# A change to a kernel

A Trainium2 kernel in Tile. Each change is traced through the code before it is run; then its result is given, and at the end why.

## The inputs

From the reference program:

~~~python
D_MODEL = 1024
BATCH = 1
SEQ = 256
DEPTH = 2
D_FF = 2816
DEEPNORM_ALPHA = (2.0 * DEPTH) ** 0.25
DEEPNORM_BETA = (8.0 * DEPTH) ** -0.25
LN_EPS = 1e-5
RMS_EPS = 1e-6
CONV_K = 4
GDN_QK_HEADS = 4
GDN_V_HEADS = 8
GDN_DK = 128
GDN_DV = 128
GDN_CHUNK = 64
GDN_QK_W = GDN_QK_HEADS * GDN_DK
GDN_V_W = GDN_V_HEADS * GDN_DV
GDN_CONV_DIM = 2 * GDN_QK_W + GDN_V_W
SSD_D_INNER = D_MODEL
SSD_HEADDIM = 64
SSD_HEADS = SSD_D_INNER // SSD_HEADDIM
SSD_GROUPS = 2
SSD_STATE = 128
SSD_CHUNK = 128
SSD_CONV_DIM = SSD_D_INNER + 2 * SSD_GROUPS * SSD_STATE
HYB_IN = GDN_CONV_DIM + GDN_V_W + 2 * GDN_V_HEADS + SSD_D_INNER + SSD_CONV_DIM + SSD_HEADS
HYB_OUT = GDN_V_W + SSD_D_INNER
NSA_HEADS = 16
NSA_GROUPS = 2
NSA_DK = 64
NSA_DV = 64
ROPE_DIM = NSA_DK // 4
ROPE_THETA = 500000.0
CMP_LEN = 32
CMP_STRIDE = 16
CMP_HIDDEN = 256
SEL_LEN = 64
SEL_TOPK = 8
SEL_LOCAL = 2
FORCE_SCORE = 1e4
WINDOW = 512
Q_BLOCK = 128
kernel_name = 'hybrid_gdn_ssd_nsa_macaron_deepnorm'
~~~

The reference program's inputs, by name, type and shape:

~~~text
x: float32 [1, 256, 1024]
positions: int32 [1, 256]
ln_g: float32 [2, 3, 1024]
ln_b: float32 [2, 3, 1024]
ffn_w_in: float32 [2, 2, 1024, 5632]
ffn_w_out: float32 [2, 2, 2816, 1024]
hyb_w_in: float32 [1, 1024, 5664]
gdn_conv_w: float32 [1, 4, 2048]
gdn_a_log: float32 [1, 8]
gdn_dt_bias: float32 [1, 8]
gdn_norm_w: float32 [1, 128]
ssd_conv_w: float32 [1, 4, 1536]
ssd_conv_b: float32 [1, 1536]
ssd_a_log: float32 [1, 16]
ssd_dt_bias: float32 [1, 16]
ssd_d: float32 [1, 16]
ssd_norm_w: float32 [1, 1024]
hyb_w_out: float32 [1, 2048, 1024]
nsa_w_in: float32 [1, 1024, 1840]
nsa_cmp_pos: float32 [1, 2, 32, 64]
nsa_cmp_w1: float32 [1, 2, 2048, 256]
nsa_cmp_w2: float32 [1, 2, 256, 64]
nsa_w_out: float32 [1, 1024, 1024]
~~~

## The kernel

This version passes the check below. Parts that the changes do not touch are left out, as marked.

~~~python
import math
from contextlib import ExitStack
import numpy as np
import concourse.bass as bass
import concourse.tile as tile
from concourse import mybir
F32 = mybir.dt.float32
F32R = mybir.dt.float32r
I32 = mybir.dt.int32
AF = mybir.ActivationFunctionType
OP = mybir.AluOpType
AX = mybir.AxisListType.X
AX2 = mybir.AxisListType.XY
PSUM = bass.MemoryType.PSUM
P = 128
# ... lines 16 to 27 left out
QUOTAS = {"M": None, "D": None, "F": None, "S": (8, 8), "Z": (4, 4), "L": (4, 4), "G": (6, 6), "X": None, "Y": None, "P": (5, 5), "Q": (5, 5), "W": (14, 28)}
KEPT = ("L", "G", "F", "X", "Y")
# ... lines 30 to 51 left out
def H3(t, h):
    return t.rearrange("p (h t) -> p h t", h=h)
# ... lines 54 to 70 left out
        return V(self, (), 0, self.shape[0], np.arange(n, dtype=np.int32).reshape(self.shape[1:]), self.dtype)
class V:
# ... lines 73 to 85 left out
    def rearrange(self, pat, **sizes):
        def toks(s):
            out, cur = [], None
            for w in s.replace("(", " ( ").replace(")", " ) ").split():
                if w == "(":
                    cur = []
                elif w == ")":
                    out.append(cur)
                    cur = None
                elif cur is None:
                    out.append([w])
                else:
                    cur.append(w)
            return out
        left, right = (toks(s) for s in pat.split("->"))
        assert left[0] == right[0] and len(left[0]) == 1
        dims = {}
        for grp, n in zip(left[1:], self.ids.shape, strict=True):
            known = 1
            free = None
            for w in grp:
                if w in sizes:
                    dims[w] = sizes[w]
                    known *= sizes[w]
                else:
                    assert free is None
                    free = w
            if free is not None:
                dims[free] = n // known
        names = [w for g in left[1:] for w in g]
        x = self.ids.reshape([dims[w] for w in names])
        x = x.transpose([names.index(w) for g in right[1:] for w in g])
        shape = []
        for g in right[1:]:
            n = 1
            for w in g:
                n *= dims[w]
            shape.append(n)
        return self._new(("re", pat, sizes), x.reshape(shape))
    def to_broadcast(self, shape):
        return self._new(("bc", list(shape)), np.broadcast_to(self.ids, shape[1:]))
# ... lines 127 to 130 left out
    def real(self):
        x = self.t.real
        for s in self.chain:
# ... lines 134 to 137 left out
            elif s[0] == "bc":
                x = x.to_broadcast(s[1])
# ... lines 140 to 147 left out
class Plan:
# ... lines 149 to 155 left out
    def __init__(self):
        self.ops = []
        self.tiles = []
        self.base = 0
# ... lines 160 to 167 left out
    def add(self, eng, fn, args, kw, alts=None):
        op = Op()
        op.eng, op.fn, op.args, op.kw, op.idx = eng, fn, args, kw, len(self.ops)
        op.prio = op.idx + self.base
# ... lines 172 to 220 left out
    def price(self, op, eng, fn, args, kw):
# ... lines 222 to 245 left out
        ptr = sum(isinstance(kw.get(k), V) for k in ("scale", "bias"))
# ... lines 247 to 254 left out
            if fn in ("tensor_copy", "tensor_scalar") and not any(ps(a) for a in src) and not ps(args[0]):
                c = N / (1.92 if N > 256 else 0.96) + 68
            elif fn == "reciprocal":
                c = N * 4 / 0.96 + 68
            elif fn == "memset":
                c = N / 0.96 + 20
            else:
                c = N / 0.96 + 67
            if fn == "scalar_tensor_tensor":
                c += 62 * isinstance(args[2], V)
            elif fn == "tensor_scalar":
                c += 62 * sum(isinstance(a, V) for a in args[2:4])
            if N > 128 and args[0].p1 - args[0].p0 <= 64:
                c += 95 if fn == "tensor_tensor" else 50 if args[0].shape[-1] < 64 else 0
            elif N > 128 and fn == "tensor_tensor" and args[0].shape[-1] < 16 and len(args[0].shape) > 3:
                c += 130
            return c
        if args[-1] is OP.pow:
            return 830.0 + 130.0 * N
        return max(250.0, {"tensor_tensor": N * 2.1 + 150, "memset": N * .83 + 36,
                           "affine_select": N * .9 + 180}.get(fn, N * 1.7 + 480))
    def latency(self, op, eng, to):
        late = eng == "tensor" and not op.quad and op.args[1].dtype != F32R and op.args[2].ids.size <= P
        return self.LAT[eng][to] + (self.LATE if late and to != "tensor" else 0.0)
    @staticmethod
    def quadrant(op):
        l, r = op.args[1:3]
        return l.p1 - l.p0 <= 64 or (op.fn != "transpose" and l.dtype != F32R and l.ids.size <= 64)
    @staticmethod
    def port(eng, fn, args):
        if eng == "gpsimd":
            return fn in ("tensor_tensor", "tensor_copy", "affine_select") and args[-1] is not OP.pow
        if eng != "vector":
            return False
        sb = [isinstance(a, V) and a.t.space == "SB" for a in args]
        if fn == "tensor_tensor":
            return sb[1] and sb[2]
        if fn == "scalar_tensor_tensor":
# ... lines 293 to 299 stand in the diff
            if op.fn == "dma_start":
                a = op.args[0] if isinstance(op.args[0], V) else op.args[1]
                op.nbytes = (a.p1 - a.p0) * a.ids.size * 4
            op.ndep = len(op.deps)
            op.ready = 0.0
            for d in op.deps:
                ops[d].succ.append(op)
            op.quad = op.eng == "tensor" and self.quadrant(op)
            op.port = self.port(op.eng, op.fn, op.args)
            op.banks = [] if op.eng == "tensor" else [t for t in op.tiles if t.space == bass.MemoryType.PSUM]
            op.words = 4 if op.eng == "tensor" and op.fn == "matmul" and op.args[1].dtype != F32R else 2
            op.dense = op.eng == "tensor" and op.args[1].dtype == F32R and op.args[2].ids.size >= 256
            op.table = self.TABLES.get(getattr(op.args[2], "name", str(op.args[2])) if op.fn == "activation" else "")
        queues = {}
        for t in sorted((t for t in self.tiles if t.order is not None), key=lambda t: t.order):
            queues.setdefault((t.tag, t.stream), []).append(t)
        heads = {k: 0 for k in queues}
        free_slots = {tag: [0.0] * n for tag, n in caps.items()}
        live = {k: 0 for k in queues}
        blocked = {k: {} for k in queues}
        engs = ("tensor", "vector", "scalar", "gpsimd", "sync")
        ready = {e: [] for e in engs}
        free = {e: 0.0 for e in engs}
        table = None
        moved = {}
        partial = False
        port = adds = 0.0
        activity = {}
        granted = []
        recent = []
        issued = [-1e9] * FETCH[0]
        order = []
        left = len(ops)
        def pending_before(tag, stream, idx):
            for k, q in queues.items():
                if k[0] == tag and k[1] != stream and k[1] not in KEPT and heads[k] < len(q) and q[heads[k]].order < idx:
                    return True
            return False
# ... lines 338 to 388 left out
        while left:
            best = None
            for e in engs:
# ... lines 392 to 397 left out
                for op in lst:
# ... lines 399 to 411 left out
                    elif op.port:
                        st = max(st, port - (200.0 if op.fn == "affine_select" else 0.0))
# ... lines 414 to 519 left out
class K:
# ... lines 521 to 531 left out
    def sm(self, shape, name, bufs=1, dtype=F32):
        n = 1
        for s in shape[1:]:
            n *= s
        if self.arena is None or self.arena[1] + n > 1024:
            self.arena = [self.m4(1024, "arena"), 0]
        t, o = self.arena
        self.arena[1] += n
        v = t[:shape[0], o:o + n]
        if dtype != F32:
            v = v.bitcast(dtype)
        if len(shape) > 2:
            names = "abcdef"[:len(shape) - 1]
            v = v.rearrange(f"p ({' '.join(names)}) -> p {' '.join(names)}", **dict(zip(names, shape[1:])))
        return v
# ... lines 547 to 554 left out
    def consts(self):
        nc = self.nc
        self.ones = self.one([P, P], "ones")
        nc.gpsimd.memset(self.ones, 1.0)
        def sel(name, op, cm, cj):
            m = self.one([P, P], name)
            nc.gpsimd.affine_select(m, self.ones, pattern=[[cj, P]], compare_op=op, fill=0.0, base=0,
                                    channel_multiplier=cm)
# ... lines 563 to 566 left out
        self.m_le = sel("m_le", OP.is_ge, -1, 1)
# ... lines 568 to 571 left out
    def copy(self, out, in_):
        self.plan.add("scalar", "activation", (out, in_, AF.Copy), {}, alts=[("vector", "tensor_copy", (out, in_), {})])
    def minus(self, out, in_):
        self.plan.add("scalar", "activation", (out, in_, AF.Copy), dict(scale=-1.0),
                      alts=[("vector", "tensor_scalar", (out, in_, -1.0, None, OP.mult), {})])
    def zero(self, t):
# ... lines 578 to 580 left out
        self.nc.sync.dma_start(H3(t, n), self.zeros[:, None, :].to_broadcast([P, n, P]))
    def split(self, hi, lo, src):
        if self.hard:
            self.nc.scalar.activation(hi, src, AF.Copy)
        else:
            self.copy(hi, src)
# ... lines 587 to 613 left out
    def rows(self, w, f, added=False):
# ... lines 615 to 619 left out
        nc.scalar.activation(lo, raw, AF.Copy, scale=-1.0)
# ... lines 621 to 645 left out
        V = self.nc.vector
# ... lines 647 to 659 left out
    def wide(self, w, n0, forms, gout):
        nc, V = self.nc, self.nc.vector
# ... lines 662 to 706 left out
        nc.scalar.activation(s, s, AF.Silu)
# ... lines 708 to 711 left out
        nc.scalar.activation(t, r, AF.Silu)
# ... lines 713 to 729 left out
    def halves(self, x, b, q):
# ... lines 731 to 735 left out
    def transpose_half(self, x, b, h, q, scale=None, c0=None):
# ... lines 737 to 744 left out
        for ks, hi, lo in self.halves(x, b, q):
            if scale is not None:
                self.plan.add("scalar", "activation", (hi, src[:, ks], AF.Copy), dict(scale=scale),
                              alts=[("vector", "tensor_scalar", (hi, src[:, ks], scale, None, OP.mult), {})])
                nc.vector.scalar_tensor_tensor(lo, src[:, ks], scale, hi.bitcast(F32), OP.mult, OP.subtract)
# ... lines 750 to 802 left out
    def proj_tok(self, x, b, w, ps, halves=False):
        if halves:
# ... lines 805 to 836 left out
        nc, V = self.nc, self.nc.vector
# ... lines 838 to 871 left out
    def scale_h(self, b):
        for c in range(2):
            s = slice(c * 512, (c + 1) * 512)
            self.nc.scalar.activation(self.ah[b][:, s], self.ah[b][:, s], AF.Copy, scale=ALPHA)
# ... lines 876 to 894 left out
    def first_steps(self, x, w_in, gtiles, gts):
# ... lines 896 to 900 left out
        for c0, tag in ((0, "acc"), (DFF, "ps")):
# ... lines 902 to 904 left out
            for n in range(4):
                for ks, hi, lo in self.halves(x, n % 2, n // 2) if c0 == 0 and n % 2 == 0 else []:
                    self.split(hi, lo, x[1][n // 2][:, n % 2, ks])
                w += self.first_weights(raws.pop(0), [slice(0, 1024)] if c0 or n > 1 else [slice(0, 512), slice(512, 1024)])
                for ks, hi, lo in self.halves(x, n % 2, n // 2) if c0 == 0 and n % 2 else []:
# ... lines 910 to 921 left out
        for b in range(2):
            sg = self.plan.tile("cv", [P, 2 * T], F32, "sg")
            nc.scalar.activation(sg, banks[0][b], AF.Silu)
# ... lines 925 to 934 left out
    def ffn(self, l, j, x, then, last=False):
# ... lines 936 to 943 left out
        def gtiles(f):
            if f // 2 not in pairs:
                pairs[f // 2] = self.m4(1024, "g", "G", F32R).rearrange("p (a t) -> p a t", a=4)
# ... lines 947 to 963 left out
        else:
# ... lines 965 to 967 left out
            for b in range(2):
                for s in range(NT):
# ... lines 970 to 972 left out
                    nc.scalar.activation(sg, ps[:, :256], AF.Silu)
# ... lines 974 to 1010 left out
        for s in range(NT, steps):
            wg, wu = (self.col_tiles([w_in[4 * NT + 4 * (s - NT) + 2 * n + e] for e in range(2)]) for n in range(2))
            self.mark = len(self.plan.ops) - 1
            for e in range(2):
# ... lines 1015 to 1017 left out
                nc.scalar.activation(sg, sg, AF.Silu)
# ... lines 1019 to 1026 left out
        for n in range(CH):
            f0 = 2 * steps + 4 * n
            gout = [self.m4(1024, name, "G", F32R).rearrange("p (f t) -> p f t", f=4) for name in ("gh", "gl")]
# ... lines 1030 to 1056 left out
        return t
    def level_masks(self):
        nc = self.nc
        hm = self.sm([P, 2], "hm")
        nc.vector.tensor_reduce(hm, self.ident.rearrange("p (q a c) -> p a q c", a=2, c=16), AX2, OP.add)
        return hm
    def conv_tile(self, ps, cw, off, n, c, bias, dst):
        nc = self.nc
        w = lambda k: cw[:, off + k * n + c:off + k * n + c + 1]
        cv, src = self.pair("cv")
        nc.scalar.activation(src, ps[:, T:], AF.Copy)
        nc.vector.tensor_tensor(src, ps[:, :T], src, OP.add)
        if bias is None:
            nc.scalar.activation(cv, src, AF.Copy, scale=w(3))
        else:
            nc.scalar.activation(cv, src, AF.Identity, scale=w(3), bias=bias)
        for d in (1, 2, 3):
            nc.vector.scalar_tensor_tensor(cv[:, d:], src[:, :T - d], w(3 - d), cv[:, d:], OP.mult, OP.add)
        nc.scalar.activation(dst, cv, AF.Silu)
    def sigmoid(self, dst, src):
        V = self.nc.vector
        V.tensor_scalar(dst, src, -1.0, 87.0, OP.mult, OP.min)
        self.nc.scalar.activation(dst, dst, AF.Exp)
        V.tensor_scalar(dst, dst, 1.0, None, OP.add)
        V.reciprocal(dst, dst)
    def rates(self, pg):
        nc = self.nc
        self.ncs = self.sm([P, 48], "ncs")
        nc.scalar.activation(self.ncs, pg[:, :48], AF.Copy, scale=-1.0)
        pt = self.bank("mp")
        nc.tensor.transpose(pt[:48, :P], self.ncs, self.ident)
        rows = self.sm([48, P], "ncsT")
        self.copy(rows, pt[:48, :P])
        self.caps.setdefault("rows", (1, bass.MemoryType.DRAM))
        self.cum = self.plan.tile("rows", [48, P], F32, "rows", space=bass.MemoryType.DRAM)
        nc.sync.dma_start(self.cum, rows)
    def decays(self, b, h0, dst):
# ... lines 1094 to 1103 stand in the diff
            for c in range(2):
                ps = self.bank("ps")
                self.proj_tok(x, b, ws[c], ps, b + c == 0)
                self.nc.scalar.activation(zs[b][:, c * 512:(c + 1) * 512], ps, AF.Silu)
    def z_gate_steps(self, x, w_in, c0, zs, gated):
        for c in range(2):
            w = self.row_tiles([w_in[c0 + 4 * c + n] for n in range(4)], 2)
            for b in range(2):
                ps = self.bank("ps")
                for k in range(KD):
                    self.mm3(ps, self.xb(x, b, k), w[k], k == 0, k == KD - 1)
                    yield
                z = zs[b][:, c * 512:(c + 1) * 512]
                self.nc.scalar.activation(z, ps, AF.Copy)
                self.nc.scalar.activation(z, z, AF.Silu)
            gated.append(c)
    def hybrid(self, x, then):
        self.arena = None
        nc, i = self.nc, self.i
        V = nc.vector
        w_in, w_col = i['hyb_w_tok'], i['hyb_w_col']
        w_out = i['hyb_w_out'][0].rearrange("(k p) n -> k p n", p=P)
        hm = self.level_masks()
        two = lambda t: t.rearrange("p (h r) -> p h r", r=2)
        cw = self.sm([P, 133], "cw")
        with self.late():
            nc.sync.dma_start(cw, i['hyb_w_cols'])
        dtb = self.row(24, "dtb", [i['gdn_dt_bias'], i['ssd_dt_bias']])
        rate = self.row(24, "rate", [i['gdn_a_log'], i['ssd_a_log']])
        gnw = cw[:, 124:125]
        one_of = self.sm([P, 64], "one_of")
        nc.gpsimd.memset(one_of, 0.0)
        nc.gpsimd.memset(one_of[:, 31:32], 1.0)
        zg, zs = ([self.m4(1024, f"{n}{b}", "Z") for b in range(2)] for n in ("zg", "zs"))
        self.z_gate(x, w_in, 0, zg)
        self.scale_h(0)
        self.scale_h(1)
        wg = self.m4(512, "wg", "W", F32R).rearrange("p (k e n) -> p k e n", e=2, n=32)
# ... lines 1142 to 1149 left out
        self.copy(smT[:64], ps)
# ... lines 1151 to 1153 left out
        sm = self.sm([P, 2, 32], "smg")
# ... lines 1155 to 1157 left out
        with _Gate(self.plan, len(self.plan.ops) - 3):
            nc.scalar.activation(rate, rate, AF.Exp)
        xs = self.sm([P, 2, 24], "xs")
        V.tensor_tensor(xs, sm[:, :, 8:32], dtb[:, None, :].to_broadcast([P, 2, 24]), OP.add)
# ... lines 1162 to 1165 left out
        nc.scalar.activation(t1, t1, AF.Exp, scale=-1.0)
# ... lines 1167 to 1177 left out
        V.scalar_tensor_tensor(g, sp, -1.0, rate[:, None, :].to_broadcast([P, 2, 24]), OP.mult, OP.mult)
        pg = self.bank("mp")
        gf = g.rearrange("p b h -> p (b h)")
        for n, m in enumerate((self.m_le, self.m_gt, self.ones)):
            nc.tensor.matmul(pg[:, n * 48:(n + 1) * 48], m, gf, start=True, stop=True)
        E = self.sm([P, 3, 2, 24], "E")
        nc.scalar.activation(E.rearrange("p a b h -> p (a b h)"), pg[:, :144], AF.Exp)
# ... lines 1185 to 1188 left out
        def gdn_conv(dests, banks=("ps", "ps")):
            for n in range(0, len(dests), 2):
                w = self.col_tiles([w_col[c] for c, _ in dests[n:n + 2]])
                for e in range(2):
                    c, dst = dests[n + e]
                    ps = self.bank(banks[e])
                    yield from self.proj_two_steps(x, w[e], ps)
                    self.conv_tile(ps, cw, 0, 16, c, None, dst)
# ... lines 1197 to 1199 left out
        for n, src in enumerate((kT, qT)):
            sq = H3(self.m4(1024, "sq"), 4)
            nc.scalar.activation(sq, src, AF.Square)
            for h in range(4):
                nc.tensor.matmul(pn[h * 32:(h + 1) * 32], one_of[:, 31 - n:63 - n], sq[:, h, :],
                                 start=n == 0, stop=n == 1, tile_position=(0, h * 32))
        snT = self.sm([P, T], "snT")
        self.copy(snT, pn)
        pn = self.bank("mp")
        for b in range(2):
            nc.tensor.transpose(pn[:, b * P:(b + 1) * P], snT[:, b * P:(b + 1) * P], self.ident)
        ss = self.sm([P, 2, 2, 4], "ss")
        rn = self.sm([P, 2, 2, 4], "rn")
        fl = lambda t: t.rearrange("p a b c -> p (a b c)")
        V.tensor_scalar(ss, pn[:, :T].rearrange("p (b h j) -> p b j h", b=2, h=4)[:, :, :2, :], 1e-6, None, OP.add)
        nc.gpsimd.tensor_tensor(fl(rn), fl(ss), self.mhalf.to_broadcast([P, 16]), OP.pow)
        rkinv = self.sm([P, 2, 4], "rkinv")
        V.tensor_tensor(rkinv, ss[:, :, 0, :], rn[:, :, 0, :], OP.mult)
        rk2 = self.sm([P, 2, 4], "rk2")
        V.tensor_tensor(rk2, rn[:, :, 0, :], rn[:, :, 0, :], OP.mult)
        rq = self.sm([P, 2, 4], "rq")
        V.tensor_scalar(rq, rn[:, :, 1, :], 128.0 ** -0.5, None, OP.mult)
        bp = self.sm([P, 2, 8], "bp")
        for b in range(2):
            V.tensor_tensor(two(bp[:, b, :]), two(beta[:, b, :]), rk2[:, b, :, None].to_broadcast([P, 4, 2]), OP.mult)
        bcT = xT = snw = None
        oT, blk, vts = [None, None], [], [None, None]
        over, turned, gated = [], [], []
        def delta():
            for b in range(2):
                tb = slice(b * P, (b + 1) * P)
                DT = H3(self.m4(1024, f"DT{b}"), 8)
                self.decays(b, 0, DT)
                pk, pq = self.bank("acc"), self.bank("acc")
                for h in range(4):
                    nc.tensor.matmul(pk[:, h * P:(h + 1) * P], kT[:, h, tb], kT[:, h, tb], start=True, stop=True)
                    nc.tensor.matmul(pq[:, h * P:(h + 1) * P], kT[:, h, tb], qT[:, h, tb], start=True, stop=True)
# ... lines 1237 to 1243 stand in the diff
                    V.scalar_tensor_tensor(AT[:, h, :], DT[:, h, :], bp[:, b, h:h + 1], km[:, h // 2, :], OP.mult, OP.mult)
                d4 = DT.rearrange("p (h r) t -> p h r t", r=2)
                V.tensor_tensor(d4, d4, qm[:, :, None, :].to_broadcast([P, 4, 2, P]), OP.mult)
                blk.append(dict(attnT=DT, AT=AT))
            QS = [slice(32 * Q, 32 * Q + 32) for Q in range(4)]
            sw = [self.m4(1024, f"sw{n}") for n in range(2)]
            z5 = lambda t: t.rearrange("p (r a b h) -> p r a b h", r=16, a=2, b=2)
            a4 = lambda t: t.rearrange("p (r a c) -> p r a c", r=16, a=2)
            Z, Zt = sw[0][:, :512], sw[0][:, 512:]
            Ab, W, tmp = (sw[1][:, o:o + 256].rearrange("p (r c) -> p r c", c=16) for o in (512, 768, 0))
            self.zero(W)
            nc.gpsimd.affine_select(W, W, pattern=[[1, 16], [-1, 16]], compare_op=OP.not_equal, fill=1.0, base=0,
                                    channel_multiplier=0)
            for b in range(2):
                yield
                for Q in range(4):
                    self.copy(z5(Z)[QS[Q], :, :, b, :].rearrange("p r a h -> p h a r"),
                              blk[b]['AT'][QS[Q], :, QS[Q]].rearrange("p h (a r) -> p h a r", a=2))
            V.transpose(Zt, Z)
            V.tensor_scalar(Ab, a4(Zt)[:, :, 0, :], hm[:, 0:1], None, OP.mult)
            V.scalar_tensor_tensor(Ab, a4(Zt)[:, :, 1, :], hm[:, 1:2], Ab, OP.mult, OP.add)
            for j in range(15):
                u = tmp[:, j + 1:, :j + 1]
                V.tensor_tensor(u, Ab[:, j + 1:, j, None].to_broadcast([P, 15 - j, j + 1]),
                                W[:, j, None, :j + 1].to_broadcast([P, 15 - j, j + 1]), OP.mult)
                V.tensor_tensor(W[:, j + 1:, :j + 1], W[:, j + 1:, :j + 1], u, OP.subtract)
                if j == ZERO_AT:
                    late = _Gate(self.plan, len(self.plan.ops) - 1)
                yield
            D2, T2, XT = self.m4(1024, "XY", "D"), self.m4(1024, "TT", "D"), H3(self.m4(1024, "XT", "D"), 16)
            Yd, Xd, Tt, T5 = (H3(t[:, o:o + 512], 16) for t in (D2, T2) for o in (0, 512))
            Ys = [H3(self.m4(1024, f"Y{b}", "D"), 8) for b in range(2)]
            with late:
                for t in Ys:
                    self.zero(t)
                nc.gpsimd.memset(Tt[:, :, 16:], 0.0)
                nc.gpsimd.memset(XT[0:32, :8, 32:], 0.0)
# ... lines 1281 to 1284 left out
            self.copy(Yd.rearrange("p k (a r) -> p k a r", a=2), Zt.rearrange("p (r a k) -> p k a r", r=16, a=2))
# ... lines 1286 to 1309 left out
            for u, v in pairs:
                self.copy(T5[v], H3(pT, 16)[v])
            for n, u in ((slice(0, 8), 0), (slice(8, 16), 2)):
                self.copy(XT[QS[u], n, :32], Xd[QS[0], n])
                self.copy(XT[QS[u + 1], n, 32:], Xd[QS[1], n])
# ... lines 1315 to 1324 left out
            for b, Y in enumerate(Ys):
                for u, v in pairs:
                    self.minus(Y[u, :, v], H3(pY, 16)[u, b * 8:b * 8 + 8])
                for q in QS:
                    self.copy(Y[q, :, q], Yd[q, b * 8:b * 8 + 8])
            yield
            U, L = slice(0, 64), slice(64, 128)
            self.copy(Ys[1][U, :, L], Ys[1][L, :, L])
# ... lines 1333 to 1337 left out
            self.copy(XT[L, :8], H3(pT[0], 8)[L])
            self.copy(XT[U, 8:], H3(pT[1], 8)[U])
# ... lines 1340 to 1348 left out
            for n, r in enumerate((kT, qT)):
# ... lines 1350 to 1352 left out
                self.copy(kx[:, n * 512:(n + 1) * 512], pt)
# ... lines 1354 to 1359 left out
            for b, d in enumerate(blk):
# ... lines 1361 to 1378 left out
                for q in range(2):
# ... lines 1380 to 1383 left out
                    if b == 0:
                        V.tensor_tensor(vx[:, q * 4:q * 4 + 4, :], H3(ps, 4),
                                        bk[:, q * 4:q * 4 + 4, None].to_broadcast([P, 4, P]), OP.mult)
                    V.tensor_tensor(vn[:, q * 4:q * 4 + 4, :], H3(ps, 4),
                                    bp[:, b, q * 4:q * 4 + 4, None].to_broadcast([P, 4, P]), OP.mult)
                d['vn'] = vn
            oT[0] = self.new_x()
            for b, d in enumerate(blk):
# ... lines 1392 to 1394 left out
                for q in range(2):
                    qs = slice(q * 4, q * 4 + 4)
                    if b == 1:
# ... lines 1398 to 1402 left out
                        V.tensor_tensor(o[:, qs, :], H3(ps, 4), eg[:, 1, qs, None].to_broadcast([P, 4, P]), OP.mult)
# ... lines 1404 to 1409 left out
                    else:
                        self.copy(o[:, qs, :], H3(ps, 4))
# ... lines 1412 to 1417 left out
                V.tensor_copy(two(rqb), rq[:, b, :, None].to_broadcast([P, 4, 2]))
# ... lines 1419 to 1421 left out
                nc.gpsimd.tensor_tensor(so[:, 3, :], so[:, 2, :], self.mhalf.to_broadcast([P, 8]), OP.pow)
                V.tensor_tensor(so[:, 3, :], so[:, 3, :], rqb, OP.mult)
                of = o.rearrange("p h t -> p (h t)")
                for q in range(2):
                    qs = slice(q * 4, q * 4 + 4)
                    for h in range(q * 4, q * 4 + 4):
                        nc.scalar.activation(o[:, h, :], o[:, h, :], AF.Copy, scale=so[:, 3, h:h + 1])
# ... lines 1429 to 1432 left out
        def space():
# ... lines 1434 to 1436 left out
            for b, d in enumerate(blk):
                tb = slice(b * P, (b + 1) * P)
                vt = H3(self.m4(1024, f"vt{b}"), 8)
                for q in range(2):
# ... lines 1441 to 1444 left out
                    V.tensor_tensor(vt[:, q * 4:q * 4 + 4, :].rearrange("p (h r) t -> p h r t", r=2),
                                    pt.rearrange("p (h r t) -> p h r t", h=2, r=2),
                                    rkinv[:, b, q * 2:q * 2 + 2, None, None].to_broadcast([P, 2, 2, P]), OP.mult)
                vts[b] = vt
            snw = self.m4(1024, "snw", "S")
            with self.late():
                nc.sync.dma_start(snw, i['ssd_norm_w'].partition_broadcast(P).rearrange("p a d -> p (a d)"))
            bcT = H3(self.m4(1024, "bcT", "S"), 4)
            xT = [H3(self.m4(1024, f"xT{n}", "S"), 4) for n in range(2)]
            dests = [(8 + n, bcT[:, n, :]) for n in (0, 2, 1, 3)] + [(n, xT[n // 4][:, n % 4, :]) for n in range(8)]
            for n in range(0, 12, 2):
                for e in range(2):
                    c, dst = dests[n + e]
                    (w,) = self.col_tiles([w_col[16 + c]])
                    ps = self.bank("ps")
                    yield from self.proj_two_steps(x, w, ps)
                    self.conv_tile(ps, cw, 64, 12, c, cw[:, 112 + c:113 + c], dst)
                if n in (6, 10):
                    over.append(n)
        def gate():
            yield from self.z_gate_steps(x, w_in, 8, zs, gated)
        def space2():
            hv = lambda t: t.rearrange("p (h d) -> p h d", d=64)
            oT[1] = self.new_x("Y")
            cbs = []
            for q in range(2):
                while len(over) <= q:
                    yield 'wait'
                cols = slice(q * 512, (q + 1) * 512)
                hs = slice(8 + q * 8, 16 + q * 8)
                xds, ys = (self.m4(1024, f"{n}{q}", "S").rearrange("p (b c) -> p b c", b=2) for n in ("xdt", "y"))
                for b in range(2):
                    tb = slice(b * P, (b + 1) * P)
                    xdt, y = xds[:, b], ys[:, b]
                    yield
                    pt = self.bank("mp")
                    for c in range(4):
                        nc.tensor.transpose(pt[:, c * P:(c + 1) * P], xT[q][:, c, tb], self.ident)
                    V.tensor_tensor(hv(xdt), hv(pt), sp[:, b, hs, None].to_broadcast([P, 8, 64]), OP.mult)
# ... lines 1484 to 1490 stand in the diff
                    G = H3(self.m4(1024, "G", "S"), 8)
                    yield
                    self.decays(b, 8 + q * 8, G)
                    V.tensor_tensor(G, G, cb[:, None, :].to_broadcast([P, 8, P]), OP.mult)
                    yield
                    ps = self.bank("mp")
                    for h in range(8):
                        r = h % 2 * 64
                        nc.tensor.matmul(ps[r:r + 64, h // 2 * P:h // 2 * P + P], xdt[:, h * 64:h * 64 + 64], G[:, h, :],
                                         start=True, stop=True)
                    yT = H3(self.m4(512, "yT", "S"), 4)
                    for c in range(4):
                        V.scalar_tensor_tensor(yT[:, c, :], xT[q][:, c, tb], cw[:, 125 + q * 4 + c:126 + q * 4 + c],
                                               ps[:, c * P:(c + 1) * P], OP.mult, OP.add)
                    if b == 1:
                        yield
                        po = self.bank("mp")
                        nc.tensor.matmul(po, cx, xds[:, 0], start=True, stop=True)
                        V.tensor_tensor(hv(y), hv(po), eg[:, 1, hs, None].to_broadcast([P, 8, 64]), OP.mult)
                    else:
                        V.tensor_tensor(hv(xdt), hv(xdt), ek[:, 0, hs, None].to_broadcast([P, 8, 64]), OP.mult)
                    yield
                    pt = self.bank("mp")
                    for c in range(4):
                        nc.tensor.transpose(pt[:, c * P:(c + 1) * P], yT[:, c, :], self.ident)
                    while len(gated) <= q:
                        yield 'wait'
                    if b == 1:
                        V.tensor_tensor(y, y, pt, OP.add)
                    V.tensor_tensor(y, y if b else pt, zs[b][:, cols], OP.mult)
                    sg = self.sm([P, 3], "sg2", bufs=2)
                    sq = self.m4(512, "ysq", "S")
                    nc.scalar.activation(sq, y, AF.Square, accum_out=sg[:, 0:1])
                    V.tensor_scalar(sg[:, 1:2], sg[:, 0:1], 1.0 / 512, 1e-6, OP.mult, OP.add)
                    nc.gpsimd.tensor_tensor(sg[:, 2:3], sg[:, 1:2], self.mhalf, OP.pow)
                    V.scalar_tensor_tensor(y, y, sg[:, 2:3], snw[:, cols], OP.mult, OP.mult)
                while len(over) < 2:
                    yield 'wait'
                for b in range(2):
                    yield
                    self.transpose_half(oT[1], b, ys[:, b], q, c0=0)
        acc = []
        def out_a():
            while len(turned) < 2:
# ... lines 1535 to 1551 left out
    def rope_tables(self):
        nc, V = self.nc, self.nc.vector
# ... lines 1554 to 1563 left out
        V.tensor_tensor(ang, pf[:, :, None].to_broadcast([P, 2, 8]), frq[:, None, :].to_broadcast([P, 2, 8]), OP.mult)
# ... lines 1565 to 1573 left out
        for n, (q, off) in enumerate(((0.25, math.pi / 2), (0.0, 0.0))):
# ... lines 1575 to 1587 left out
            nc.scalar.activation(o, r, AF.Sin)
# ... lines 1589 to 1591 left out
    def rope(self, x, b, heads):
        c, s = (t[:, b, None, :].to_broadcast([P, heads, 8]) for t in self.cs)
# ... lines 1594 to 1599 left out
        self.tt(f, x1, s, OP.mult)
        self.tt(x1, a, d, OP.subtract)
        self.tt(x2, e, f, OP.add)
    def nsa(self, x, then):
        self.arena = None
        nc, i = self.nc, self.i
        V = nc.vector
        w_in = i['nsa_w_tok']
        BIG = 2.0 ** 100
        pos = self.sm([P, 2, 16], "cpos")
        w2r = self.sm([P, 2, 2, 64], "w2r")
        with self.late():
            nc.sync.dma_start(pos.rearrange("p v i -> p (v i)"), i['nsa_cmp_pos'])
            nc.sync.dma_start(w2r, i['nsa_cmp_w2'][0].rearrange("v (a p) d -> p v a d", p=P))
        w2d = self.sm([P, 2, 2, 64], "w2d")
        for c in range(2):
            nc.gpsimd.tensor_copy(w2d[:, :, c, :], w2r[:, 0])
        self.rope_tables()
        def chunk(r):
            return [w for n, k in enumerate((3, 3, 2)) for w in self.row_tiles([i['nsa_w_kv'][r, n, :, :k * 280]], k)]
        ws = [chunk(r) for r in range(2)]
        ktok = self.m4(1024, "ktok").rearrange("p (b r g c d) -> p b r g c d", b=2, r=2, g=2, c=2)
        vtok = self.m4(512, "vtok").rearrange("p (b r d) -> p b r d", b=2, r=2)
        gat = self.sm([P, 2, 48], "gat")
        def kv(b):
            for r in range(2):
                ps = self.bank("ps")
                yield from self.proj_tok_steps(x, b, ws[r], ps[:, :280])
                nc.scalar.activation(ktok[:, b, r, :, 0, :], H3(ps[:, :128], 2), AF.Copy)
                self.copy(vtok[:, b, r, :], ps[:, 128:256])
                self.copy(gat[:, b, r * 24:(r + 1) * 24], ps[:, 256:280])
        mz = self.m4(T, "mz")
        nc.gpsimd.memset(mz, 0.0)
        nc.gpsimd.affine_select(mz[:, P:], mz[:, P:], pattern=[[-1, P]], compare_op=OP.is_ge, fill=-BIG, base=0,
                                channel_multiplier=1)
        cm = self.sm([P, 2, 2, 15], "cm")
        for b in range(2):
# ... lines 1637 to 1645 stand in the diff
            return m
        b16, b64 = blk("b16", 16), blk("b64", 64)
        i4 = self.sm([P, 32], "i4")
        V.tensor_reduce(i4, self.ident.rearrange("p (n j) -> p j n", j=32), AX, OP.add)
        q = [self.m4(1024, f"q{b}") for b in range(2)]
        qT = [H3(self.m4(1024, f"qT{b}"), 8) for b in range(2)]
        qs = [[H3(self.m4(1024, f"qs{b}{g}", dtype=F32R), 8) for g in range(2)] for b in range(2)]
        def queries(g, w, bs):
            gs = slice(g * 512, (g + 1) * 512)
            for b in bs:
                ps = self.bank("ps")
                for k in range(KD):
                    self.mm3(ps, self.xb(x, b, k), w[k], k == 0, k == KD - 1)
                    yield
                nc.scalar.activation(q[b][:, gs], ps, AF.Copy, scale=0.125)
                yield
                pt = self.bank("mp")
                for c in range(4):
                    nc.tensor.transpose(pt[:, c * P:(c + 1) * P], q[b][:, g * 512 + c * P:g * 512 + (c + 1) * P], self.ident)
                self.copy(qT[b][:, g * 4:g * 4 + 4, :], H3(pt, 4))
                self.rope(H3(q[b][:, gs], 8), b, 8)
                yield
                pt = self.bank("mp")
                for c in range(4):
                    nc.tensor.transpose(pt[:, c * P:(c + 1) * P], q[b][:, g * 512 + c * P:g * 512 + (c + 1) * P], self.ident)
                s = qs[b][g].rearrange("p (c two) t -> p c two t", two=2)
                up, dn = slice(0, 64), slice(64, 128)
                for e, (hi, lo) in enumerate(((up, dn), (dn, up))):
                    src = H3(pt, 4)[hi]
                    self.copy(s[hi, :, e, :], src)
                    V.tensor_tensor(s[lo, :, e, :], src, s[hi, :, e, :].bitcast(F32), OP.subtract)
                done.add(("q", g, b))
        kd = [self.m4(1024, f"kd{n}", dtype=F32R).rearrange("p (g r t) -> p g r t", g=2, r=2) for n in range(2)]
        def keys(b):
            self.rope(ktok[:, b, :, :, 0, :].rearrange("p r g d -> p (r g) d"), b, 4)
            nc.gpsimd.tensor_copy(ktok[:, b, :, :, 1, :], ktok[:, b, :, :, 0, :])
            pt = self.bank("mp")
# ... lines 1683 to 1703 left out
                self.sigmoid(gat[:, b], gat[:, b])
                done.add(("k", b))
                self.scale_h(b)
                yield
            yield from queries(1, self.row_tiles([w_in[4 + n] for n in range(4)], 2), range(2))
        kcb = self.sm([P, 2, 2, 16], "kcb")
        vbd = self.m4(1024, "vbd").rearrange("p (g n d) -> p g n d", g=2, n=8)
        F = self.m4(1024, "F").rearrange("p (v g t) -> p v g t", v=2, g=2)
        X = self.m4(1024, "X").rearrange("p (v k g c) -> p v k g c", v=2, k=16, g=2)
        def compress_in():
            nc.gpsimd.memset(X[:, :, :, :, 15:16], 0.0)
            for v in range(2):
                ps = self.bank("ps")[:, :T]
                yield from self.proj_steps(x, wc[v], ps)
                for g in range(2):
                    src = ps[g * 64:(g + 1) * 64]
                    self.copy(F[0:64, v, g, :], src)
                    self.copy(F[64:128, v, g, 0:255], src[:, 1:256])
                for a in range(2):
                    f = F[:, v, :, 16 * a:16 * a + 240].rearrange("p g (c k two) -> p k g c two", k=8, two=2)[:, :, :, :, 0]
                    V.tensor_tensor(X[:, v, a * 8:(a + 1) * 8, :, :15], f,
                                    pos[:, v, a * 8:(a + 1) * 8, None, None].to_broadcast([P, 8, 2, 15]), OP.add)
            done.add("X")
        def compress():
            yield from wait("X")
            for v in range(2):
                ph = self.bank("mp")[:, :256]
                for h in range(4):
                    r3 = H3(self.arrive(i['nsa_w_one'][v, h]), 4)
                    for c in range(4):
                        nc.tensor.matmul(ph[c * 32:(c + 1) * 32], X[:, v, h * 4 + c].rearrange("p g c -> p (g c)"),
                                         r3[:, c, :], start=h == 0, stop=h == 3, tile_position=(0, c * 32))
                    yield
                part = self.sm([P, 256], "part", bufs=2)
                self.copy(part, ph)
                yield
                pm = self.bank("mp")
# ... lines 1741 to 1747 stand in the diff
                    for a in range(2):
                        nc.tensor.matmul(pk[:, :32], w2d[:, a].rearrange("p c d -> p (c d)"),
                                         hid[:, a].rearrange("p g c -> p (g c)"), start=a == 0, stop=a == 1)
                    V.tensor_tensor(kcb, H3(pk[:, :32], 2)[:, :, None, :].to_broadcast([P, 2, 2, 16]),
                                    b64[:, None, :, None].to_broadcast([P, 2, 2, 16]), OP.mult)
                else:
                    hr = self.m4(512, "hr").rearrange("p (a g n c) -> p a g n c", a=2, g=2, n=8)
                    V.tensor_copy(hr.rearrange("p a g n c -> p (a g) n c"),
                                  hid.rearrange("p a g c -> p (a g) c")[:, :, None, :].to_broadcast([P, 4, 8, 16]))
                    yield
                    pv = self.bank("mp")
                    for g in range(2):
                        for a in range(2):
                            nc.tensor.matmul(pv[:, g * 64:(g + 1) * 64], hr[:, a, g].rearrange("p n c -> p (n c)"),
                                             w2r[:, 1, a, :], start=a == 0, stop=a == 1)
                    V.tensor_tensor(vbd, H3(pv[:, :128], 2)[:, :, None, :].to_broadcast([P, 2, 8, 64]),
                                    b16[:, None, :, None].to_broadcast([P, 2, 8, 64]), OP.mult)
        def cmp_probs(g, b):
            gv = gat[:, b, g * 24:(g + 1) * 24].rearrange("p (h r) -> p h r", r=3)
            pc = self.bank("mp")[:, :P]
            for c in range(4):
                nc.tensor.matmul(pc[c * 32:(c + 1) * 32], kcb[:, g].rearrange("p h c -> p (h c)"), qT[b][:, g * 4 + c, :],
                                 start=True, stop=True, tile_position=(0, c * 32))
            turned = self.sm([P, P], "cmpT", bufs=2)
            self.copy(turned, pc)
            yield
            pc = self.bank("mp")
            nc.tensor.transpose(pc[:, :P], turned, self.ident)
            e = self.sm([P, 8, 16], "ecmp", bufs=2)
            nc.gpsimd.memset(e[:, :, 15:16], 0.0)
            ev = e[:, :, :15]
            V.tensor_tensor(ev, H3(pc[:, :128], 8)[:, :, :15], cm[:, 1, b, None, :].to_broadcast([P, 8, 15]), OP.add)
            mx = self.sm([P, 3, 8], "mxc", bufs=2)
            V.tensor_reduce(mx[:, 0], ev, AX, OP.max)
            V.tensor_tensor(ev, ev, mx[:, 0, :, None].to_broadcast([P, 8, 15]), OP.subtract)
            nc.scalar.activation(ev, ev, AF.Exp)
            V.tensor_tensor(ev, ev, cm[:, 0, b, None, :].to_broadcast([P, 8, 15]), OP.mult)
# ... lines 1785 to 1788 left out
            V.tensor_tensor(ev, ev, mx[:, 2, :, None].to_broadcast([P, 8, 15]), OP.mult)
# ... lines 1790 to 1792 left out
            self.copy(eT[b][:, g], pt[:, :P])
# ... lines 1794 to 1798 left out
        def attend(g, b):
# ... lines 1800 to 1803 left out
            for half in range(2):
                sc = self.sm([P, 2, 2, 4], "asum", bufs=4)
                tiles = []
                for h0 in range(0, 4, per):
# ... lines 1808 to 1810 left out
                    for n in range(per):
                        h = 2 * (h0 + n) + half
# ... lines 1813 to 1816 left out
                    if h0 % (2 if b else 4) == 0:
                        tiles.append(self.m4(1024, "P", "P").rearrange("p (h r t) -> p h r t", r=2, t=N))
                    pt_ = tiles[-1]
                    hb = h0 % (2 if b else 4)
                    for n in range(per):
                        for r in range(2):
                            V.tensor_tensor_reduce(pt_[:, hb + n, r, :], s4[:, n, r, :], mz[:, T - N:], -1.0, BIG, OP.add, OP.min,
                                                   accum_out=nm[:, n, r:r + 1])
                            nc.scalar.activation(pt_[:, hb + n, r, :], pt_[:, hb + n, r, :], AF.Exp, scale=-1.0,
                                                 bias=nm[:, n, r:r + 1], accum_out=sc[:, 0, r, h0 + n:h0 + n + 1])
# ... lines 1827 to 1830 left out
                for n, t in enumerate(tiles):
                    if n == 0 and (b or half):
                        for h in range(nh):
                            for r in range(2):
                                nc.scalar.activation(t[:, h, r], t[:, h, r], AF.Copy, scale=sc[:, 1, r, h:h + 1])
                        continue
                    V.tensor_tensor(t, t, sc[:, 1, :, n * nh:(n + 1) * nh].rearrange("p r h -> p h r")[:, :, :, None].to_broadcast([P, nh, 2, N]),
                            OP.mult)
                for r in range(2):
                    tq = None
                    for kb in range(b + 1):
# ... lines 1842 to 1845 left out
                        if b == 0:
                            if r == 0:
                                tl = self.m4(1024, "PT", "Q")
                            dst = tl[:, r * 512:(r + 1) * 512]
                        else:
                            if kb == 0:
                                tl = self.m4(1024, "PT", "Q")
                            dst = tl[:, kb * 512:(kb + 1) * 512]
                        self.copy(dst, pt)
                        PT[half, r, kb] = dst
# ... lines 1856 to 1871 left out
            for ks, hi, lo in self.halves(oT, b, g):
# ... lines 1873 to 1902 left out
    def run(self, stages):
# ... lines 1904 to 1908 left out
        def spin(*heads):
            for n in heads:
                nc.tensor.matmul(warm[:, :n * P], self.ones, self.ones[:, None, :].to_broadcast([P, n, P]),
                                 start=True, stop=True)
        tab = self.one([P, 1], "tab")
        nc.scalar.activation(tab, self.mhalf, AF.Silu)
# ... lines 1915 to 2017 left out
~~~

## The check

Each version is built for the chip and then run in the instruction-level simulator with its race detector on. The run must end, and the outputs must be finite and agree with the reference within bounds. A version can fail by a data race, a semaphore race, a deadlock, NaN or inf, wrong values, a read of memory that it has not written, or a refusal by the build. The simulator fills memory that was never written with NaN and refuses most reads of bytes that still belong to an earlier tile. Tile gives a tile its slot at its first write; tiles of one tag take their slots in the order in which the code first writes them, while other ready work may be reordered; a deadlock over slots is found when the kernel is built. The race detector takes semaphore waits and drains, with what follows from them, as order. Queue order serves between TensorE's matmuls and transposes, except in the row-tile case below; on another engine it does not order a compute instruction's write after an earlier compute instruction's read, whatever the distance. It also counts as data races, when nothing orders them, two engines on one PSUM bank and 32-partition quadrant, reads included; two matmuls from different row tiles of one tiling mode into one bank and quadrant; and two Pool instructions in which different Q7 cores both read or both write the same 16 partitions, the cores being counted from each operand's start partition. A wait on an engine's compute instruction covers its earlier compute instructions. Most reads of SBUF or PSUM bytes last written under another tensor's name are refused, padding included.

## Change 1, to the kernel above

~~~diff
--- before.py
+++ after.py
@@ -293,7 +293,7 @@
             return sb[1] and sb[3]
         return fn in ("tensor_copy", "tensor_scalar") and sb[0] and sb[1]
     TURN = 100.0
-    TABLES = {"Exp": "exp", "Silu": "silu", "Sin": "silu"}
+    TABLES = {"Exp": "exp", "Tanh": "exp", "Silu": "silu", "Sin": "silu"}
     def order(self, caps):
         ops = self.ops
         for op in ops:
@@ -1094,10 +1094,10 @@
         nc = self.nc
         o = b * 24 + h0
         nc.sync.dma_start(dst, self.cum[o:o + 8].to_rows(P))
-        nc.gpsimd.affine_select(dst, dst, pattern=[[0, 8], [1, P]], compare_op=OP.is_ge, fill=1e30, base=0,
-                                channel_multiplier=-1)
         for h in range(8):
-            nc.scalar.activation(dst[:, h, :], dst[:, h, :], AF.Exp, scale=-1.0, bias=self.ncs[:, o + h:o + h + 1])
+            nc.scalar.activation(dst[:, h, :], dst[:, h, :], AF.Abs, scale=-1.0, bias=self.ncs[:, o + h:o + h + 1])
+        dst = dst.rearrange("p h t -> p (h t)")
+        nc.scalar.activation(dst, dst, AF.Exp, scale=-1.0)
     def z_gate(self, x, w_in, c0, zs):
         ws = [self.row_tiles([w_in[c0 + 4 * c + n] for n in range(4)], 2) for c in range(2)]
         for b in range(2):
@@ -1237,7 +1237,7 @@
                 kq = self.m4(1024, "kq")
                 km, qm = H3(kq[:, :512], 4), H3(kq[:, 512:], 4)
                 V.tensor_tensor(km, H3(pk, 4), self.m_lt[:, None, :].to_broadcast([P, 4, P]), OP.mult)
-                self.copy(qm, H3(pq, 4))
+                V.tensor_tensor(qm, H3(pq, 4), self.m_le[:, None, :].to_broadcast([P, 4, P]), OP.mult)
                 AT = H3(self.m4(1024, f"AT{b}"), 8)
                 yield
                 for h in range(8):
@@ -1484,7 +1484,7 @@
                     pc = self.bank("mp")[:, :(2 - b) * P]
                     nc.tensor.matmul(pc, bcT[:, q, tb], bcT[:, 2 + q, b * P:T], start=True, stop=True)
                     cb = self.sm([P, P], "cb", bufs=2)
-                    self.copy(cb, pc[:, :P])
+                    V.tensor_tensor(cb, pc[:, :P], self.m_le, OP.mult)
                     if b == 0:
                         cx = self.sm([P, P], "cx")
                         self.copy(cx, pc[:, P:])
@@ -1637,9 +1637,11 @@
             nc.gpsimd.affine_select(cm[:, 0, b, :], self.ones[:, :15], pattern=[[-16, 15]], compare_op=OP.is_ge,
                                     fill=0.0, base=b * P - 31, channel_multiplier=1)
         V.tensor_scalar(cm[:, 1], cm[:, 0], BIG, -BIG, OP.mult, OP.add)
+        halves = self.sm([P, 8], "halves")
+        nc.gpsimd.memset(halves, 0.5)
         def blk(name, w):
             m = self.sm([P, P // w], name)
-            nc.gpsimd.affine_select(m, self.ones[:, :P // w], pattern=[[-w, P // w]], compare_op=OP.is_ge, fill=0.0,
+            nc.gpsimd.affine_select(m, halves[:, :P // w], pattern=[[-w, P // w]], compare_op=OP.is_ge, fill=0.0,
                                     base=0, channel_multiplier=1)
             nc.gpsimd.affine_select(m, m, pattern=[[w, P // w]], compare_op=OP.is_ge, fill=0.0,
                                     base=w - 1, channel_multiplier=-1)
@@ -1741,7 +1743,9 @@
                 for a in range(2):
                     nc.tensor.matmul(pm[:, a * 32:(a + 1) * 32], part[:, a * P:(a + 1) * P], i4, start=True, stop=True)
                 hid = self.sm([P, 2, 2, 16], "hid", bufs=2)
-                nc.scalar.activation(hid.rearrange("p a g c -> p (a g c)"), pm[:, :64], AF.Silu)
+                fh = hid.rearrange("p a g c -> p (a g c)")
+                nc.scalar.activation(fh, pm[:, :64], AF.Tanh, scale=0.5)
+                V.scalar_tensor_tensor(fh, fh, 1.0, pm[:, :64], OP.add, OP.mult)
                 if v == 0:
                     yield
                     pk = self.bank("mp")
~~~

### Trace

1. The hunks in the diff's order.
 - `TABLES` gains `"Tanh": "exp"`. It is read only where the planner sets `op.table`.
 - `decays` loses the Pool `affine_select`. Eight `Exp` activations become eight `Abs` activations in place, followed by one `Exp` over a flattened [P, 1024] view of `dst`.
 - `delta`: `qm` (SBUF, half of `kq`) is written by a Vector product of `pq` (tag "acc", PSUM) with `self.m_le`.
 - `space2`: `cb` [P, P] is written by a Vector product of `pc[:, :P]` (tag "mp") with `m_le`.
 - `nsa`: new `halves` [P, 8] in the arena, memset to 0.5. `blk` selects from it instead of `self.ones`.
 - `compress`: `Silu` into `hid` becomes `Tanh(0.5 z)` into `fh`, then `(fh + 1) * pm`.

2. Table entry. `op.table = self.TABLES.get(getattr(op.args[2], "name", ...))` is a planning label. The ScalarE page of the Trainium skill puts tanh with exp in one set and abs in every set, so the label agrees. `Abs` gives `None`, as `Copy` does. The real table loads are placed before each activation that needs one, whatever the planner's label says, so a wrong label would likely cost only time.

3. What do the new `decays` values hold? `self.ncs = -pg[:, :48]`, and pg's first 48 columns are `m_le` times `g`, the inclusive running sum of `g`. With `g = -sp * exp(rate)` non-positive, ncs is non-negative and rises with the token index. The DMA writes `dst[p, h, t] = ncs[t]`.
 - Old form, t >= p: exp(-ncs[t] + ncs[p]). Old form, t < p: exp(-1e30 + ...) = 0.
 - New form: |ncs[p] - ncs[t]|, then exp of its negative.
 - p=0, t=0: 1 both ways. p=5, t=100: ncs[100] >= ncs[5], so the absolute value is ncs[100]-ncs[5] and the result is the old one. p=127, t=127: 1.
 - p=100, t=5: formerly 0, now exp(-(ncs[100]-ncs[5])), between 0 and 1. It is finite, so a later multiply by 0 gives 0 and no NaN.
 Rounding in the running sum could make a difference slightly negative where it should be near zero. The effect is exp(-tiny) against exp(+tiny), of no weight.
 So every reader of `dst` must now mask t < p for itself.

4. Reader one, GDN. `DT` goes to `AT = DT * bp * km`. `km` is already `pk * m_lt`, so its lower half is 0 and finite DT values there vanish. The definition of `m_lt` is left out, but the old code relied on it for strictness. On the diagonal and above, DT is unchanged, and below it the name and the old product require zeros. If `m_lt` kept t < p, the old AT would have been all zero, so it keeps t > p.
 Then `V.tensor_tensor(d4, d4, qm...)`. Formerly `qm` was unmasked and relied on DT's zeros. Now it carries `m_le = sel("m_le", OP.is_ge, -1, 1)`, which keeps -p + j >= 0, i.e. j >= p, the very condition of the removed select (`channel_multiplier=-1`, pattern `[1, P]`). At p=100, t=5 qm is 0; at p=t=64 it is 1 times pq. The layout also fits: `qm` is [P, 4, P] with t innermost, and `m_le[:, None, :]` broadcasts over heads. `attnT=DT` is thus the old matrix.

5. Reader two, SSD. `self.decays(b, 8 + q * 8, G)` is followed by `G * cb[:, None, :]`. `cb` is the product of `pc[:, :P]` and `m_le`. The partition index is the key token and the column the query token, as in the old mask. For b=0, pc spans 256 columns and the first 128 are block 0 against block 0; for b=1, pc is [P, 128], block 1 against block 1. Both are diagonal blocks, so a triangular mask is right. `cx`, the cross block, is copied from `pc[:, P:]` unmasked, as it must be. No third printed call of `decays` exists.

6. Flattened view. `dst.rearrange("p h t -> p (h t)")`: `left` has three single-name groups, ids shape (8, 128), reshaped to (1024,). `of = o.rearrange("p h t -> p (h t)")` does the same on a like view. The rebinding is local, so the caller's `DT` and `G` keep their shape. The views cover the same 1024 columns, all written by the DMA and then by the eight `Abs` (h = 0, 3, 7 take columns 0-127, 384-511, 896-1023). Does the wide `Exp` wait for them? The operands overlap, both on ScalarE through one tile; Tile records a read after write and adds the semaphore. Bias `self.ncs[:, o+h:...]` is the same [P,1] operand as before; o+h stays at most 24+23=47 within 48.

7. Legality of the PSUM reads. Each new Vector product has exactly one PSUM input (pq, pc, or pm) and an SBUF fp32 output, within the limit of one PSUM tensor input. `pq` holds four 128-column matmul outputs, all written before. `pc[:, :P]` on Vector and the `cx` copy on ScalarE may share a bank. Could they collide? Tile serialises two engines on one bank of a tensor, so no race. `m_le` is all 128 partitions, written in `consts` by Pool.

8. Compress arithmetic. silu(z) = z(1 + tanh(z/2))/2. New `hid` = (tanh(0.5z)+1)z = 2 silu(z), with `scalar_tensor_tensor(fh, fh, 1.0, pm[:, :64], OP.add, OP.mult)` read as (in0 op0 scalar) op1 in1, the order that `conv_tile` uses. A factor of 2 must be removed for v=0 and v=1.
 - v=0: `kcb = pk * b64`; b64 is now 0.5 in its blocks, so the factor is gone.
 - v=1: `vbd = pv * b16` through `hr`, a copy of `hid`; b16 is 0.5, also gone.
 For strongly negative z, tanh+1 loses relative digits but the absolute error is about 1e-7 times |z|, harmless.

9. `halves` and `blk`. blk("b16", 16) reads `halves[:, :8]`, exactly its width; blk("b64", 64) reads `halves[:, :2]`. First select keeps p - w j >= 0, second, on `m`, keeps w-1-p+w j >= 0; at w=64, p=70: j=1 only, value 0.5. The memset is on Pool and the select follows on Pool, same partitions, each core on its own sixteen, with Tile's dependency besides. The local name hides nothing: the method is called as `self.halves`. Are b16 or b64 used elsewhere? The printed uses are only the two in step 8; parts of `cmp_probs` and `attend` are left out, and a use there would be off by 2.

10. Space. `sm` advances the arena by 8 columns. A shift may move one allocation across a 1024-column boundary; the whole sum cannot be formed because rope's and attend's lines are left out. Growth is 32 bytes per partition. `hid` and `cb` keep their sizes, and no bank is added; `pm` is held one instruction longer, and its release does not depend on the following `bank("mp")`.

11. Counts used by gates. The gate at `len(self.plan.ops) - 3` lies before any `decays`, and `late = _Gate(..., len - 1)` names the op just added, so altered op counts do not displace either.

12. Weighing. The masks moved from the decay tiles to both printed consumers, and the doubled `hid` is met by both halved selectors. Remaining doubts are an unseen reader of b16/b64, which would give wrong values, and an arena shift that could press on slots. The riskiest new access is the unmasked DT read in the product with `qm`, closed by the `qm` line with `self.m_le`. The forecast is that the version passes.

Verdict before the run: it passes the check (chance of passing: 86 in 100).

### Result

The version passed the check.

## Why change 1 passed

A near version produced NaN or inf:

~~~text
NonfiniteError: dt.float32@G_620_3475_set+896:[[1024, 128], [1, 128]]_acted has 2790 nonfinite elements, 17.02880859375%
~~~

From that version to this one:

~~~diff
--- before.py
+++ after.py
@@ -1095,9 +1095,8 @@
         o = b * 24 + h0
         nc.sync.dma_start(dst, self.cum[o:o + 8].to_rows(P))
-        if h0 < 8:
-            nc.gpsimd.affine_select(dst, dst, pattern=[[0, 8], [1, P]], compare_op=OP.is_ge, fill=1e30, base=0,
-                                    channel_multiplier=-1)
         for h in range(8):
-            nc.scalar.activation(dst[:, h, :], dst[:, h, :], AF.Exp, scale=-1.0, bias=self.ncs[:, o + h:o + h + 1])
+            nc.scalar.activation(dst[:, h, :], dst[:, h, :], AF.Abs, scale=-1.0, bias=self.ncs[:, o + h:o + h + 1])
+        dst = dst.rearrange("p h t -> p (h t)")
+        nc.scalar.activation(dst, dst, AF.Exp, scale=-1.0)
     def z_gate(self, x, w_in, c0, zs):
         ws = [self.row_tiles([w_in[c0 + 4 * c + n] for n in range(4)], 2) for c in range(2)]
@@ -1239,5 +1238,5 @@
                 km, qm = H3(kq[:, :512], 4), H3(kq[:, 512:], 4)
                 V.tensor_tensor(km, H3(pk, 4), self.m_lt[:, None, :].to_broadcast([P, 4, P]), OP.mult)
-                self.copy(qm, H3(pq, 4))
+                V.tensor_tensor(qm, H3(pq, 4), self.m_le[:, None, :].to_broadcast([P, 4, P]), OP.mult)
                 AT = H3(self.m4(1024, f"AT{b}"), 8)
                 yield
@@ -1493,5 +1492,5 @@
                     yield
                     self.decays(b, 8 + q * 8, G)
-                    V.scalar_tensor_tensor(G, G, 1.0, cb[:, None, :].to_broadcast([P, 8, P]), OP.min, OP.mult)
+                    V.tensor_tensor(G, G, cb[:, None, :].to_broadcast([P, 8, P]), OP.mult)
                     yield
                     ps = self.bank("mp")
~~~

The risk lies below the diagonal, t < p, where the Pool select no longer writes 1e30. `ncs` is non-negative and rises with the token, so `-ncs[t] + ncs[p]` is positive there and a bare `Exp` can overflow fp32. The line that prevents this is `AF.Abs, scale=-1.0, bias=self.ncs[...]`, followed by `Exp` with `scale=-1.0`: the exponent is never positive and every result lies between 0 and 1. The masked `cb` then multiplies a finite number by zero.

The near version skipped the select for `h0 >= 8` and kept the bare `Exp`. Its message names G at `+896:[[1024, 128], [1, 128]]_acted`, head 7 of the SSD tile, with 2790 of 16384 elements nonfinite (17.0288%), all in an activation's output. Its `OP.min` with 1.0 stood in the later Vector instruction, after the inf had been written and refused. For `h0 < 8` the select still protected that version.

The deciding rule is the arithmetic of the code, plus the check's ban on inf on the way, which the message shows. Whether that late clamp would have given right values on a chip is not run.

The trace in hindsight. The forecast was right. Step 3 decided it: the absolute difference gives values "between 0 and 1", hence finite before the mask. It did not spell out that the bare exponential overflows for t < p, which the near run shows. Step 4 rests on a left-out line: the old product proves only that `m_lt` keeps something on or above the diagonal, since DT already zeroed t < p; its own zeros there come from the name. The result shows that this doubt did no harm to the outputs; it settles the unseen use of `b16` or `b64` in step 9 for the simulator only, and the slot pressure of step 10 by the build, where slots are judged.

To carry over. When a mask is moved from before an exponential to after it, check the sign and size of the exponent in the masked region: in this check a later clamp or zero comes too late, since an inf that the activation has written is already refused there.
